# A change to a kernel

A Trainium2 kernel in raw Bass. Each change is traced through the code before it is run; then its result is given, and at the end why.

## The inputs

From the reference program:

~~~python
D_MODEL = 1024
BATCH = 1
SEQ = 256
DEPTH = 1
CHUNK = 64
Q_BLOCK = 128
MIX_WIDTH = D_MODEL
CONV_CH = MIX_WIDTH // 2
CONV_K = 31
N_HEADS = 8
V_HEAD_DIM = (MIX_WIDTH - CONV_CH) // N_HEADS
QK_NOPE_DIM = 64
QK_ROPE_DIM = 32
QK_HEAD_DIM = QK_NOPE_DIM + QK_ROPE_DIM
Q_LORA_RANK = D_MODEL // 4
KV_LORA_RANK = D_MODEL // 8
ROPE_THETA = 10000.0
IN_WIDTH = 2 * CONV_CH + Q_LORA_RANK + KV_LORA_RANK + QK_ROPE_DIM
N_GROUPS = 4
EXPERTS_PER_GROUP = 8
N_EXPERTS = N_GROUPS * EXPERTS_PER_GROUP
TOP_K = 2
D_EXPERT = D_MODEL // 4
EPS = 1e-6
DEPTH_2 = 2
N_MIXERS = 2
N_LRU_LAYERS = (DEPTH_2 + 1) // 2
N_POOL_LAYERS = DEPTH_2 // 2
D_FF = 11 * D_MODEL // 4
D_RNN = 5 * D_MODEL // 4
LRU_HEADS = 16
LRU_HEAD_DIM = D_RNN // LRU_HEADS
CONV_WIDTH = 4
LRU_C = 8.0
POOL_WINDOWS = (2, 4, 8, 16)
POOL_GROUPS = len(POOL_WINDOWS)
POOL_GROUP_DIM = D_MODEL // POOL_GROUPS
PLE_DIM = 256
RMS_EPS = 1e-6
_drawn_inputs = setup_inputs
def setup_inputs(seed=0):
    out = dict(first_inputs(seed))
    for name, value in second_inputs(seed + 1).items():
        if name != "x":
            out[name + "_2"] = value
    return out
def setup_inputs(seed=0):
    import zlib
    import numpy as np
    out = dict(_drawn_inputs(seed))
    spreads = {}
    factors = {'b_ada': 4.516,
     'norm_mix': 8.0,
     'conv_b': 8.0,
     'conv_ln_g': 8.0,
     'conv_ln_b': 8.0,
     'q_a_norm': 8.0,
     'kv_a_norm': 8.0,
     'q_norm': 8.0,
     'k_norm': 8.0,
     'norm_ffn': 7.681,
     'b_group': 8.0,
     'b_expert': 8.0,
     'lru_conv_b_2': 171.584,
     'lru_b_a_2': 200.0,
     'lru_b_x_2': 200.0,
     'pool_b_2': 61.557,
     'ple_norm_2': 175.296,
     'ffn1_norm_2': 8.0,
     'mix_norm_2': 5.638,
     'lru_w_a_2': 46.48,
     'lru_w_x_2': 25.64,
     'lru_a_param_2': 41.112,
     'pool_scale_2': 6.896,
     'ffn2_norm_2': 8.0,
     'lru_w_in_2': 8.0,
     'lru_conv_w_2': 8.0,
     'lru_w_out_2': 8.0,
     'ple_w_gate_2': 2.951}
    for name, (base, spread) in spreads.items():
        noise = np.random.default_rng([zlib.crc32(name.encode()), seed]).standard_normal(out[name].shape)
        drawn = base * np.exp(spread * noise) if base else spread * noise
        out[name] = __import__('jax').numpy.asarray(drawn.astype(out[name].dtype))
    for name, factor in factors.items():
        out[name] = (out[name] * factor).astype(out[name].dtype)
    return out
~~~

## The kernel

This version passes the check below. Parts that the changes do not touch are left out, as marked.

~~~python
from contextlib import ExitStack
import concourse.bass as bass
from concourse import mybir
F32 = mybir.dt.float32
F32R = mybir.dt.float32r
I32 = mybir.dt.int32
ALU = mybir.AluOpType
ACT = mybir.ActivationFunctionType
AX = mybir.AxisListType.X
P = 128
T = 256
TT = T // P
D = 1024
KD = D // P
# ... lines 15 to 27 left out
EXPERTS = GROUPS * PER_GROUP
# ... lines 29 to 34 left out
KR = D_RNN // P
# ... lines 36 to 50 left out
N_PAIRS = EXPERTS // 2 + 4
PER_SET = 4
SETS = N_PAIRS // PER_SET
# ... lines 54 to 65 left out
VEC_B = [("ffn1_norm_2", 16), ("mix_norm_2", 16), ("ffn2_norm_2", 16), ("ple_norm_2", 16),
# ... lines 67 to 73 left out
        self.sem, self.n, self.counts, self.known = sem, 0, {}, False
    def up(self, key=None, by=1):
        self.n += by
        self.counts[key] = self.n
        return by
    def at(self, key):
        return self.counts[key] if self.known else self.counts.get(key, 1)
# ... lines 81 to 87 left out
def weight_stream():
# ... lines 89 to 93 left out
    def units(stage, names, n, index):
        gate, up, down = names
# ... lines 96 to 98 left out
        blocks = [(down, index, k * P, m * P, 1) for m in range(KD) for k in range(n)]
        for j in range(N_DOWN):
            entries.append(((stage, "down", j), blocks[j * PER_LOAD:(j + 1) * PER_LOAD],
# ... lines 102 to 130 left out
def build(nc, a, consts, out):
    ctx = ExitStack()
    with ctx:
# ... lines 134 to 148 left out
        first_unit = E["ffn1_0", "unit", 0]
# ... lines 150 to 156 left out
        xT = sb("xT", [P, KD, T])
        with nc.sbuf_tensor("one_hot", [P, 2, TT, SET], F32R) as one_hot:
            pass
        normed = sb("normed", [P, KR, T])
# ... lines 161 to 166 left out
        with nc.sbuf_tensor("dense_squares", [P, KD, T], F32) as dense_squares:
            pass
        h_hi = sb("h_hi", [P, 2, 2 * T], F32R)
# ... lines 170 to 223 left out
        head, attn, mix, moe = (Stage(signal, n) for n in ("head", "attn", "mix", "moe"))
# ... lines 225 to 229 left out
        ffn = {k: Stage(signal, k) for k in ("ffn1_0", "ffn2_0", "ffn1_1", "ffn2_1")}
# ... lines 231 to 238 left out
        cosT, sinT = normed[:, KD, :], normed[:, KD + 1, :]
# ... lines 240 to 252 left out
        q_sq = normed[:, 0:HEADS, :]
# ... lines 254 to 272 left out
        block_hi, block_lo = (h[:, :, :].rearrange("p a n -> p (a n)") for h in (h_hi, h_lo))
# ... lines 274 to 282 left out
        slot_gate = scratch(N_PAIRS)
# ... lines 284 to 316 left out
        def load_experts(L):
            for e in range(EXPERTS):
                p, b = e // 2, e % 4
                for part in range(3):
# ... lines 321 to 324 left out
                    if p >= 2 and part == 2:
                        L.wait_ge(moe.pe.sem, moe.pe.at(("down", p - 2)))
# ... lines 327 to 329 left out
        def sync_program(L):
            L.dma_start(x_tok, a["x"].rearrange("(t p) d -> p t d", p=P)).then_inc(
                x_in.sem, x_in.up("x", 16))
            for i, (_, _, k, width, _) in enumerate(entries):
                j = i - N_RAW
                if i == E["ffn1_0", "unit", 0]:
                    load_experts(L)
                    L.wait_ge(moe.pe.sem, moe.pe.at(("down", N_PAIRS - 2)))
                if i == E["ffn1_0", "unit", 2]:
                    L.wait_ge(moe.pe.sem, moe.pe.at(("down", N_PAIRS - 1)))
# ... lines 340 to 353 left out
        def tensor_program(T_):
# ... lines 355 to 452 left out
                    last.then_inc(head.pe.sem, head.pe.up(("xT", k // 2)))
            T_.wait_ge(head.act.sem, head.act.at("c"))
            T_.wait_ge(head.dve.sem, head.dve.at(("xT", 0)))
# ... lines 456 to 465 left out
                T_.wait_ge(head.dve.sem, head.dve.at(("xT", g)))
# ... lines 467 to 650 left out
            for t in range(TT):
                dst = bank[1][:, t * 64:t * 64 + NR]
                for k in range(KD):
                    T_.matmul(dst, normed[:, k, t * P:(t + 1) * P], w_route[:, k, :],
# ... lines 655 to 657 left out
            for n in range(4):
# ... lines 659 to 661 left out
                for k in range(4):
                    last = T_.transpose(bank[2 + n][:, k * P:(k + 1) * P],
                                        normed[:, 4 * half + k, t * P:(t + 1) * P], ident)
# ... lines 665 to 728 left out
            def down(p):
# ... lines 730 to 744 left out
                last.then_inc(moe.pe.sem, moe.pe.up(("down", p)))
            def combine(p):
                T_.wait_ge(moe.dve.sem, moe.dve.at(("slot_gate", p)))
                T_.wait_ge(moe.dve.sem, moe.dve.at(("block_lo", p)))
                final = p == N_PAIRS - 1
# ... lines 750 to 771 left out
            for p in range(N_PAIRS):
# ... lines 773 to 783 left out
                down(p)
            combine(N_PAIRS - 1)
            def feed_forward(name, turn=None):
                st = ffn[name]
# ... lines 788 to 814 left out
                for m in range(KD):
                    if m >= 2:
                        T_.wait_ge(st.dve.sem, st.dve.at(("xT", m - 2)))
                    for k in range(N_FF):
                        j, n = divmod(m * N_FF + k, PER_LOAD)
                        i = E[name, "down", j]
# ... lines 821 to 829 left out
                    if m < KD - 1:
                        last.then_inc(st.pe.sem, st.pe.up(("down", m)))
# ... lines 832 to 841 left out
            def embedding(layer):
                st, name, before = ple[layer], f"ple_{layer}", ffn[f"ffn2_{layer}"]
                T_.wait_ge(before.dve.sem, before.dve.at(("p_lo", 1)))
                T_.wait_ge(before.dve.sem, before.dve.at(("xT", KD - 1)))
# ... lines 846 to 856 left out
            feed_forward("ffn1_0")
# ... lines 858 to 904 left out
            feed_forward("ffn2_0", lambda: turn_p(0, ffn["ffn2_0"]))
# ... lines 906 to 941 left out
            feed_forward("ffn2_1", lambda: turn_p(1, ffn["ffn2_1"]))
# ... lines 943 to 948 left out
            for t in range(TT):
                for half in range(2):
                    b = 1 + 2 * t + half
                    for k in range(4):
                        last = T_.transpose(bank[b][:, k * P:(k + 1) * P],
                                            normed[:, 4 * half + k, t * P:(t + 1) * P], ident)
                    last.then_inc(st.pe.sem, st.pe.up(("y", t, half)))
        def scalar_program(S):
# ... lines 957 to 976 left out
            def square(st, src, k, n=KD, key="x"):
                S.activation(squares_of(st)[:, k, :], src[:, k, :], ACT.Square).then_inc(
                    st.act.sem, st.act.up((key, "sq", k)))
            def hi(st, key, k, src):
                S.activation(a_hi[:, k, :], src, ACT.Copy).then_inc(st.act.sem,
                                                                    st.act.up((key, k)))
# ... lines 983 to 997 left out
            for k in range(KD):
                if k % 2 == 0:
                    S.wait_ge(head.dve.sem, head.dve.at(("xT", k // 2)))
                square(head, xT, k)
# ... lines 1002 to 1011 left out
            for k in range(KD):
                S.wait_ge(head.dve.sem, head.dve.at(("h", k)))
                hi(head, "h_hi", k, normed[:, k, :])
# ... lines 1015 to 1095 left out
            for j in range(HEADS // 2):
                S.wait_ge(attn.dve.sem, attn.dve.at(("y", j)))
                hi(attn, "y_hi", KC + j, normed[:, KC + j, :])
# ... lines 1099 to 1101 left out
            for c in range(KC):
# ... lines 1103 to 1105 left out
                square(mix, conv, c, KC, "conv")
            root(mix, "conv")
            for c in range(KC):
# ... lines 1109 to 1114 left out
                hi(mix, "y_hi", c, conv[:, c, :])
            ahead(("out", 2))
            ahead(("out", 3))
            for k in range(KD):
                S.wait_ge(mix.dve.sem, mix.dve.at(("xT", k)))
                if k == 0:
                    S.wait_ge(mix.pe.sem, mix.pe.at(("conv", "sum")))
                square(mix, xT, k)
# ... lines 1123 to 1140 left out
            for p in range(N_PAIRS):
# ... lines 1142 to 1145 left out
                    moe.act.sem, moe.act.up(("silu", p)))
                S.wait_ge(moe.pe.sem, moe.pe.at(("hidden_t", p)))
                if p >= 2:
                    S.wait_ge(moe.pe.sem, moe.pe.at(("down", p - 2)))
                S.activation(hidden_t[p % 2], pair(0)[:, 0, :].rearrange("p (k n) -> p k n", k=2),
                             ACT.Copy).then_inc(moe.act.sem, moe.act.up(("hidden_t", p)))
                if p == N_PAIRS - 1:
                    splits(E["ffn1_0", "unit", 1])
                g, k = p // PER_SET + 1, 2 * (p % PER_SET)
                if g < SETS:
                    copy_chosen(g, k, 0)
                S.wait_ge(moe.pe.sem, moe.pe.at(("down", p)))
                S.wait_ge(moe.dve.sem, moe.dve.at(("slot_gate", p)))
                if p:
                    S.wait_ge(moe.pe.sem, moe.pe.at(("combined", p - 1)))
                for half in range(2):
                    S.activation(block_hi[:, half * 512:(half + 1) * 512], bank[2 + half][:, :],
                                 ACT.Copy, scale=slot_gate[:, p:p + 1]).then_inc(
                        moe.act.sem, moe.act.up(("block_hi", p, half)))
            def scaled_split(st, k, free):
                square(st, xT, k)
                S.wait_ge(st.dve.sem, st.dve.at(("h", k)))
                if k == 0:
                    free()
                hi(st, "h_hi", k, normed[:, k, :])
            def scaled_splits(st, wait_x, free):
                for k in range(KD):
                    wait_x(k)
                    scaled_split(st, k, free)
            def feed_forward(name, then, turn=None):
                st = ffn[name]
                ahead((name, "unit", 0))
                root(st, "x")
                for u in range(N_FF):
                    h, b = hid[:, u % 2, :].rearrange("p (c t) -> p c t", c=2), 2 * (u % 3)
                    S.wait_ge(w_used.sem, w_used.at(E[name, "unit", u]))
                    if u >= 2:
                        S.wait_ge(st.dve.sem, st.dve.at(("hid_lo", u - 2)))
                    S.activation(h, psum[:, b:b + 2, T:2 * T], ACT.Copy).then_inc(
                        st.act.sem, st.act.up(("copied", u)))
                    if u < N_FF - 2:
                        splits(E[name, "unit", u] + 1 + AHEAD)
                    S.wait_ge(st.dve.sem, st.dve.at(("scaled", u)))
                    S.activation(h[:, 0, :], h[:, 0, :], ACT.Silu).then_inc(
                        st.act.sem, st.act.up(("silu", u)))
                    S.wait_ge(st.dve.sem, st.dve.at(("hid", u)))
                    S.activation(h_all[:, u, 0:T], h[:, 0, :], ACT.Copy).then_inc(
                        st.act.sem, st.act.up(("hid_hi", u)))
                for m in range(KD):
                    if m == 0:
                        splits(E[name, "down", 0] + AHEAD)
                    if m < KD - 1:
                        S.wait_ge(st.pe.sem, st.pe.at(("down", m)))
                    else:
                        S.wait_ge(w_used.sem, w_used.at(E[name, "down", N_DOWN - 1]))
                    if m < 2:
                        S.wait_ge(st.dve.sem, st.dve.at(("hid_lo", N_FF - 2 + m)))
                    else:
                        S.wait_ge(st.dve.sem, st.dve.at(("xT", m - 2)))
                    S.activation(hid[:, m % 2, 0:T], bank[6 + m % 2][:, T:2 * T], ACT.Copy,
                                 scale=0.5).then_inc(st.act.sem, st.act.up(("half", m)))
                    S.wait_ge(st.dve.sem, st.dve.at(("xT", m)))
                    then(m)
                    splits(E[name, "down", 0] + (m + 1) * N_FF // PER_LOAD + AHEAD)
                    if m == 4 and turn:
                        turn()
            def turn_p(st):
                for k in range(2):
                    S.wait_ge(st.dve.sem, st.dve.at("pT"))
                    hi(st, "p_hi", KD + k, pT[:, k, :])
            def embedding(layer):
                st, name = ple[layer], f"ple_{layer}"
                ahead((name, "gate", 0))
                ahead((name, "gate", 2))
                root(st, "x")
                for j in range(4):
                    if j == 3:
                        ahead((name, "gate", 3))
                    g = sg[:, 2 * j:2 * j + 2, :]
                    S.wait_ge(st.dve.sem, st.dve.at(("gate", j)))
                    S.activation(g, g, ACT.Sigmoid).then_inc(st.act.sem, st.act.up(("gate", j)))
            def last_unit(name):
                return lambda: S.wait_ge(w_used.sem, w_used.at(E[name, "unit", N_FF - 1]))
            scaled_splits(ffn["ffn1_0"], lambda k: S.wait_ge(moe.dve.sem, moe.dve.at(("xT", k))),
                          lambda: S.wait_ge(moe.pe.sem, moe.pe.at(("down", N_PAIRS - 1))))
            feed_forward("ffn1_0", lambda m: scaled_split(lru, m, last_unit("ffn1_0")))
            S.dma_start(arena[:, 0:2 * KR * BAND], a["bands"]).then_inc(band_in.sem,
                                                                       band_in.up("all", 16))
            S.wait_ge(lru.dve.sem, lru.dve.at("abs"))
            S.activation(lru_e, lru_e, ACT.Exp, scale=-1.0).then_inc(lru.act.sem,
                                                                     lru.act.up("exp"))
            def gelu_pair(j):
                g = lru_gelu[:, 2 * j:2 * j + 2, :]
                w = hid[:, j % 2, :].rearrange("p (c t) -> p c t", c=2)
                S.wait_ge(lru.dve.sem, lru.dve.at(("evac", 5 + j)))
                if j >= 2:
                    S.wait_ge(lru.dve.sem, lru.dve.at(("gelu", j - 2)))
                S.activation(w, g, ACT.Square).then_inc(lru.act.sem, lru.act.up(("g_sq", j)))
                S.wait_ge(lru.act.sem, lru.act.at(("g_sq", j)))
                S.activation(w, w, ACT.Copy, scale=0.044715, bias=1.0).then_inc(
                    lru.act.sem, lru.act.up(("g_poly", j)))
                S.wait_ge(lru.dve.sem, lru.dve.at(("g_cube", j)))
                S.activation(w, w, ACT.Tanh, scale=0.7978845608028654).then_inc(
                    lru.act.sem, lru.act.up(("tanh", j)))
            def scan_gates(half):
                for c in range(half * HALF, (half + 1) * HALF):
                    bk = pair(gate_bank[c])
                    S.wait_ge(lru.pe.sem,
                              lru.pe.at(("gates", min(c + 1, (half + 1) * HALF - 1))))
                    S.activation(normed[:, c, :], bk[:, 0, :], ACT.Sigmoid,
                                 bias=col("lru_b_a_2", c)).then_inc(lru.act.sem,
                                                                    lru.act.up(("r", c)))
                    S.activation(i_of[:, c, :], bk[:, 1, :], ACT.Sigmoid,
                                 bias=col("lru_b_x_2", c)).then_inc(lru.act.sem,
                                                                    lru.act.up(("ig", c)))
            def scan_half(half):
                chunks = range(half * HALF, (half + 1) * HALF)
                rt = normed[:, half * HALF:(half + 1) * HALF, :]
                S.wait_ge(lru.act.sem, lru.act.at(("ig", KR - 1)))
                for c in chunks:
                    S.activation(a_of[:, c, :], normed[:, c, :], ACT.Exp,
                                 scale=log_rate[:, c:c + 1])
                    S.activation(i_of[:, c, :], normed[:, c, :], ACT.Tanh,
                                 scale=lru_z[:, c:c + 1]).then_inc(lru.act.sem,
                                                                   lru.act.up(("th", c)))
                    S.wait_ge(lru.act.sem, lru.act.at(("th", c)))
                    S.activation(normed[:, c, :], a_of[:, c, :], ACT.Square).then_inc(
                        lru.act.sem, lru.act.up(("a_sq", c)))
                S.wait_ge(lru.dve.sem, lru.dve.at(("mult", chunks[-1])))
                S.activation(rt, rt, ACT.Sqrt).then_inc(lru.act.sem, lru.act.up(("root", half)))
                for c in chunks:
                    S.wait_ge(lru.dve.sem, lru.dve.at(("y", c)))
                    if c == 0:
                        S.wait_ge(w_used.sem, w_used.at(E["lru_in", 9]))
                    hi(lru, "y_hi", c, lru_gelu[:, c, :])
            ahead(("lru_in", 0))
            ahead(("lru_in", 2))
            root(lru, "x")
            ahead(("lru_in", 3))
            ahead(("lru_in", 4))
            ahead(("lru_in", 5))
            gelu_pair(0)
            ahead(("lru_in", 6))
            scan_gates(0)
            gelu_pair(1)
            ahead(("lru_in", 7))
            gelu_pair(2)
            ahead(("lru_in", 8))
            scan_gates(1)
            gelu_pair(3)
            ahead(("lru_in", 9))
            gelu_pair(4)
            scan_half(0)
            scan_half(1)
            for j in range(KR // 2):
                ahead(("lru_out", j))
            scaled_splits(ffn["ffn2_0"], lambda k: S.wait_ge(lru.dve.sem, lru.dve.at(("xT", k))),
                          lambda: S.wait_ge(w_used.sem, w_used.at(E["lru_out", KR // 2 - 1])))
            feed_forward("ffn2_0", lambda m: scaled_split(ple[0], m, last_unit("ffn2_0")),
                         lambda: turn_p(ffn["ffn2_0"]))
            embedding(0)
            scaled_splits(ffn["ffn1_1"],
                          lambda k: S.wait_ge(ple[0].dve.sem, ple[0].dve.at(("xT", k // 2))),
                          lambda: S.wait_ge(w_used.sem, w_used.at(E["ple_0", "gate", 3])))
            feed_forward("ffn1_1", lambda m: scaled_split(pool_mix, m, last_unit("ffn1_1")))
            root(pool_mix, "x")
            ahead("pool_w")
            S.wait_ge(pool_mix.dve.sem, pool_mix.dve.at(("x", "roots")))
# ... lines 1314 to 1322 left out
            scaled_splits(ffn["ffn2_1"],
                          lambda k: S.wait_ge(pool_mix.dve.sem, pool_mix.dve.at(("xT", k))),
                          lambda: S.wait_ge(w_used.sem, w_used.at(E["pool_w"])))
            feed_forward("ffn2_1", lambda m: scaled_split(ple[1], m, last_unit("ffn2_1")),
                         lambda: turn_p(ffn["ffn2_1"]))
            embedding(1)
            for k in range(KD):
                S.wait_ge(ple[1].dve.sem, ple[1].dve.at(("xT", k // 2)))
                square(tail, xT, k)
# ... lines 1332 to 1338 left out
        def vector_program(V):
# ... lines 1340 to 1408 left out
                V.wait_ge(head.pe.sem, head.pe.at(("xT", j)))
                V.tensor_copy(xT[:, 2 * j:2 * j + 2, :], pair(1 + j)).then_inc(
                    d.sem, d.up(("xT", j)))
# ... lines 1412 to 1414 left out
            for k in range(0, KD, 2):
                V.tensor_tensor(normed[:, k:k + 2, :], xT[:, k:k + 2, :], rstd2,
                                ALU.mult).then_inc(d.sem, d.up(("normed", k)))
# ... lines 1418 to 1445 left out
            for k in range(KD + 1):
                if k < KD:
                    V.tensor_scalar(normed[:, k, :], normed[:, k, :], gmod[:, 0, k:k + 1],
                                    mod[:, k:k + 1], ALU.mult, ALU.add).then_inc(
                        d.sem, d.up(("h", k)))
                if k:
                    lo(head, "h_lo", k - 1, normed[:, k - 1, :], "h_hi")
# ... lines 1453 to 1507 left out
            for j in range(HEADS // 2):
# ... lines 1509 to 1523 left out
                V.tensor_tensor(q_sq[0:QK, 2 * j:2 * j + 2, :], pair(b2)[0:QK],
                                normed[0:QK, KD + 1:KD + 2, :].to_broadcast([QK, 2, T]),
# ... lines 1526 to 1560 left out
            for j in range(HEADS // 2):
                V.wait_ge(attn.pe.sem, attn.pe.at(("y", j)))
                V.tensor_copy(normed[:, KC + j, :], pair(1 + j)[:, 0, :]).then_inc(
                    d.sem, d.up(("y", j)))
                lo(attn, "y_lo", KC + j, normed[:, KC + j, :], "y_hi")
# ... lines 1566 to 1596 left out
                                           ALU.mult, ALU.add).then_inc(d.sem, d.up(("xT", m)))
# ... lines 1598 to 1601 left out
            for k in range(KD):
                V.scalar_tensor_tensor(normed[:, k, :], xT[:, k, :], gmod[:, 1, k:k + 1], rstd,
                                       ALU.mult, ALU.mult).then_inc(d.sem, d.up(("scaled2", k)))
            for k in range(KD):
                V.wait_ge(d.sem, d.at(("scaled2", k)))
                V.tensor_scalar(normed[:, k, :], normed[:, k, :],
# ... lines 1608 to 1693 left out
                step(V.tensor_scalar(index_f, index_f, float(P), row_no, ALU.mult, ALU.add))
                step(V.tensor_copy(index_i[:, :], index_f), "index")
                step(V.tensor_scalar(first_e, first_e, float(SLOTS), -float(SLOTS), ALU.mult,
                                     ALU.add))
                for t in range(TT):
                    V.tensor_tensor(pr[:, t, :], rank[:, t, :], first_e, ALU.add).then_inc(
                        d.sem, d.up())
                step(V.tensor_scalar(scr, rank, MARK + SLOTS, None, ALU.is_ge))
                step(V.tensor_tensor(pr, pr, scr, ALU.mult))
                for hot, spot_ in ((hot1, spot1), (hot2, spot2)):
                    step(V.tensor_tensor(hot, hot, pr, ALU.mult))
                    step(V.tensor_reduce(spot_, hot, AX, ALU.add))
            def spread_others(g):
                gated, hot = gated_hot[g % 2], one_hot[:, g % 2]
                V.wait_ge(moe.pe.sem, moe.pe.at(("hot_t", PER_SET * (g - 1) - 1)))
                for t in range(TT):
                    step(V.tensor_scalar(gated[:, t, :], slot_no, spot1[:, t, :], gate1[:, t, :],
                                         ALU.is_equal, ALU.mult))
                    step(V.tensor_scalar(spare[:, 0:2, :].rearrange("p a n -> p a n"), slot_no.rearrange(
                        "p (a n) -> p a n", a=2), spot2[:, t, :], gate2[:, t, :], ALU.is_equal,
                        ALU.mult))
                    step(V.tensor_tensor(gated[:, t, :].rearrange("p (a n) -> p a n", a=2),
                                         gated[:, t, :].rearrange("p (a n) -> p a n", a=2), spare,
                                         ALU.add), ("gated", g))
                V.wait_ge(moe.pe.sem, moe.pe.at(("chosen", g - 2, KD - 1)))
                V.tensor_scalar(hot, gated, 0.0, None, ALU.is_gt).then_inc(d.sem, d.up(("hot", g)))
            def copy_chosen(g, k, b):
                V.wait_ge(moe.pe.sem, moe.pe.at(("chosen", g, k)))
                if k == 1 and g >= 2:
                    V.wait_ge(moe.pe.sem, moe.pe.at(("gate_up", PER_SET * (g - 1) - 1)))
                V.tensor_copy(chosen[g % 2][:, k, :], bank[b][:, :]).then_inc(
                    d.sem, d.up(("chosen", g, k)))
            for n in range(4):
                V.wait_ge(moe.act.sem, moe.act.at(("h2_hi", n)))
                at = slice(n % 2 * 512, (n % 2 + 1) * 512)
                V.tensor_tensor(h2_lo[:, n // 2, at], bank[2 + n][:, :],
                                h2_hi[:, n // 2, at].bitcast(F32), ALU.subtract).then_inc(
                    d.sem, d.up(("h2_lo", n)))
            spread_set(0)
            place_others()
            for k in range(1, KD, 2):
                copy_chosen(0, k, k % 4)
            spread_set(1)
            for p in range(N_PAIRS):
                V.wait_ge(moe.pe.sem, moe.pe.at(("hot_t", p)))
                if p >= 2:
                    V.wait_ge(moe.pe.sem, moe.pe.at(("combined", p - 2)))
                V.tensor_scalar(turned_hot[p % 2], pair(1)[:, 0, :], 0.0, None, ALU.is_gt).then_inc(
                    d.sem, d.up())
                V.tensor_reduce(slot_gate[:, p:p + 1], pair(1)[:, 0, :], AX, ALU.max).then_inc(
                    d.sem, d.up(("slot_gate", p)))
                V.wait_ge(moe.act.sem, moe.act.at(("silu", p)))
                V.tensor_tensor(hidden[p % 2], hidden[p % 2], bank[0][:, 2 * P:4 * P],
                                ALU.mult).then_inc(d.sem, d.up(("hidden", p)))
                if p == N_PAIRS - 1:
                    splits(E["ffn1_0", "unit", 1])
                g, k = p // PER_SET + 1, 2 * (p % PER_SET)
                if g < SETS:
                    copy_chosen(g, k + 1, 1)
                V.wait_ge(d.sem, d.n)
                for half in range(2):
                    V.wait_ge(moe.act.sem, moe.act.at(("block_hi", p, half)))
                    if p and half == 0:
                        V.wait_ge(moe.pe.sem, moe.pe.at(("combined", p - 1)))
                    at = slice(half * 512, (half + 1) * 512)
                    V.scalar_tensor_tensor(block_lo[:, at], bank[2 + half][:, :],
                                           slot_gate[:, p:p + 1], block_hi[:, at].bitcast(F32),
                                           ALU.mult, ALU.subtract).then_inc(
                        d.sem, d.up(("block_lo", p)))
                if p % PER_SET == PER_SET - 1 and g + 1 < SETS:
                    if g + 1 < LAST_SET:
                        spread_set(g + 1)
                    else:
                        spread_others(g + 1)
            def add_banks(st, key, factor):
                for m in range(KD):
                    if m < 6:
                        V.wait_ge(st.pe.sem, st.pe.at((key, m // 2)))
                    else:
                        V.wait_ge(w_used.sem, w_used.at(E[key]))
# ... lines 1774 to 1784 stand in the diff
                if k:
                    lo(st, "h_lo", k - 1, normed[:, k - 1, :], "h_hi")
                if k == KD - 1:
                    lo(st, "h_lo", k, normed[:, k, :], "h_hi")
            def scaled_splits(st, wait_x, gain):
                for k in range(KD):
                    wait_x(k)
                    scaled_split(st, k, gain)
            def gain_of(name, layer):
                return lambda k: col(name, layer * KD + k)
            def feed_forward(name, then, turn=None):
                st, d = ffn[name], ffn[name].dve
                def add(u):
                    h, b = hid[:, u % 2, :].rearrange("p (c t) -> p c t", c=2), 2 * (u % 3)
                    V.wait_ge(st.act.sem, st.act.at(("copied", u)))
                    V.tensor_tensor(h, psum[:, b:b + 2, 0:T], h, ALU.add).then_inc(
                        d.sem, d.up(("added", u)))
                def hidden_lo(u):
                    V.wait_ge(st.act.sem, st.act.at(("hid_hi", u)))
                    V.tensor_tensor(h_all[:, u, T:2 * T], hid[:, u % 2, 0:T],
                                    h_all[:, u, 0:T].bitcast(F32), ALU.subtract).then_inc(
                        d.sem, d.up(("hid_lo", u)))
                ahead((name, "unit", 0))
                sum_squares_start(st, "x", KD, 6)
                add(0)
                sum_squares_end(st, "x", 7)
                for u in range(N_FF):
                    h = hid[:, u % 2, :].rearrange("p (c t) -> p c t", c=2)
                    if u:
                        hidden_lo(u - 1)
                        add(u)
                    V.wait_ge(d.sem, d.n)
                    V.tensor_tensor(h, h, rstd2, ALU.mult).then_inc(d.sem, d.up(("scaled", u)))
                    if u < N_FF - 2:
                        splits(E[name, "unit", u] + 1 + AHEAD)
                    V.wait_ge(st.act.sem, st.act.at(("silu", u)))
                    V.wait_ge(d.sem, d.n)
                    V.tensor_tensor(h[:, 0, :], h[:, 0, :], h[:, 1, :], ALU.mult).then_inc(
                        d.sem, d.up(("hid", u)))
                hidden_lo(N_FF - 1)
                for m in range(KD):
                    if m == 0:
                        splits(E[name, "down", 0] + AHEAD)
                    V.wait_ge(st.act.sem, st.act.at(("half", m)))
                    V.scalar_tensor_tensor(xT[:, m, :], bank[6 + m % 2][:, 0:T], 0.5, xT[:, m, :],
                                           ALU.mult, ALU.add).then_inc(d.sem, d.up())
                    V.wait_ge(d.sem, d.n)
                    V.tensor_tensor(xT[:, m, :], xT[:, m, :], hid[:, m % 2, 0:T],
                                    ALU.add).then_inc(d.sem, d.up(("xT", m)))
                    V.wait_ge(d.sem, d.n)
                    then(m)
                    splits(E[name, "down", 0] + (m + 1) * N_FF // PER_LOAD + AHEAD)
                    if m == 4 and turn:
                        turn()
            def turn_p(st):
                V.wait_ge(st.pe.sem, st.pe.at("pT"))
                V.tensor_copy(pT, pair(2)).then_inc(st.dve.sem, st.dve.up("pT"))
                for k in range(2):
                    lo(st, "p_lo", KD + k, pT[:, k, :], "p_hi")
                st.dve.counts["p_lo", 1] = st.dve.n
            def embedding(layer):
                st, name, before = ple[layer], f"ple_{layer}", ffn[f"ffn2_{layer}"]
                d = st.dve
                ahead((name, "gate", 0))
                sum_squares_start(st, "x", KD, 3)
                ahead((name, "gate", 2))
                sum_squares_end(st, "x", 3)
                def start(j):
                    V.wait_ge(w_used.sem, w_used.at(E[name, "gate", max(j, 1)]))
                    V.wait_ge(d.sem, d.n)
                    V.tensor_tensor(sg[:, 2 * j:2 * j + 2, :], pair(j), rstd2,
                                    ALU.mult).then_inc(d.sem, d.up(("gate", j)))
                def end(j):
                    g, x2 = sg[:, 2 * j:2 * j + 2, :], xT[:, 2 * j:2 * j + 2, :]
                    V.wait_ge(st.act.sem, st.act.at(("gate", j)))
                    if j < 3:
                        V.wait_ge(st.pe.sem, st.pe.at(((name, "proj"), j)))
                    else:
                        V.wait_ge(w_used.sem, w_used.at(E[name, "proj"]))
                    V.tensor_tensor(g, g, pair(4 + j), ALU.mult).then_inc(d.sem,
                                                                          d.up(("proj", j)))
                    V.wait_ge(d.sem, d.n)
                    V.tensor_tensor(x2, x2, g, ALU.add).then_inc(d.sem, d.up(("xT", j)))
                for j in range(4):
                    if j == 3:
                        ahead((name, "gate", 3))
                    start(j)
# ... lines 1872 to 1879 stand in the diff
            def chain(ins, key=None):
                ins.then_inc(lru.dve.sem, lru.dve.up(key))
                V.wait_ge(lru.dve.sem, lru.dve.n)
            chain(V.tensor_scalar(lru_v, param, -1.0, None, ALU.mult))
            chain(V.tensor_tensor(lru_e, lru_v, param, ALU.max), "abs")
            V.wait_ge(lru.act.sem, lru.act.at("exp"))
            chain(V.tensor_scalar(lru_z, lru_e, 2.0, None, ALU.add))
            chain(V.reciprocal(lru_z, lru_z))
            chain(V.tensor_tensor(lru_z, lru_z, lru_e, ALU.mult))
            chain(V.tensor_tensor(lru_z2, lru_z, lru_z, ALU.mult))
            chain(V.tensor_scalar(log_rate, lru_z2, 1.0 / 17, 1.0 / 15, ALU.mult, ALU.add))
            for n in (13, 11, 9, 7, 5, 3, 1):
                chain(V.tensor_tensor(log_rate, log_rate, lru_z2, ALU.mult))
                chain(V.tensor_scalar(log_rate, log_rate, 1.0 / n, None, ALU.add))
            chain(V.tensor_tensor(log_rate, log_rate, lru_z, ALU.mult))
            chain(V.tensor_scalar(lru_v, lru_v, 0.0, None, ALU.max))
            chain(V.scalar_tensor_tensor(log_rate, log_rate, 2.0, lru_v, ALU.mult, ALU.add))
            chain(V.tensor_scalar(lru_z, log_rate, LRU_C, None, ALU.mult))
            chain(V.tensor_scalar(log_rate, log_rate, -LRU_C, None, ALU.mult), "rates")
            def evacuate(n, b, dst, key):
                V.wait_ge(w_used.sem, w_used.at(E["lru_in", key]))
                V.tensor_tensor(dst, pair(b), rstd2, ALU.mult).then_inc(d.sem, d.up(("evac", n)))
            def convolve(c):
                V.wait_ge(d.sem, d.n)
                V.tensor_scalar(lru_xc[:, c, :], normed[:, c, :], col("lru_conv_w_2", 3 * KR + c),
                                col("lru_conv_b_2", c), ALU.mult, ALU.add).then_inc(
                    d.sem, d.up(("conv", c)))
                for k in range(3):
                    shift = 3 - k
                    V.wait_ge(d.sem, d.n)
                    V.scalar_tensor_tensor(
                        lru_xc[:, c, shift:], normed[:, c, 0:T - shift],
                        col("lru_conv_w_2", k * KR + c), lru_xc[:, c, shift:],
                        ALU.mult, ALU.add).then_inc(d.sem, d.up(("conv", c)))
            def gelu_cube(j):
                w = hid[:, j % 2, :].rearrange("p (c t) -> p c t", c=2)
                V.wait_ge(lru.act.sem, lru.act.at(("g_poly", j)))
                V.tensor_tensor(w, w, lru_gelu[:, 2 * j:2 * j + 2, :], ALU.mult).then_inc(
                    d.sem, d.up(("g_cube", j)))
            def gelu_end(j):
                g = lru_gelu[:, 2 * j:2 * j + 2, :]
                w = hid[:, j % 2, :].rearrange("p (c t) -> p c t", c=2)
                V.wait_ge(lru.act.sem, lru.act.at(("tanh", j)))
                V.scalar_tensor_tensor(g, w, 1.0, g, ALU.add, ALU.mult).then_inc(
                    d.sem, d.up(("gelu", j)))
            def scan_gates(half):
                for c in range(half * HALF, (half + 1) * HALF):
                    V.wait_ge(lru.act.sem, lru.act.at(("ig", c)))
                    V.tensor_tensor(lru_xc[:, c, :], lru_xc[:, c, :], i_of[:, c, :],
                                    ALU.mult).then_inc(d.sem, d.up(("gated", c)))
            def scan_half(half):
                chunks = range(half * HALF, (half + 1) * HALF)
                for c in chunks:
                    V.wait_ge(lru.act.sem, lru.act.at(("a_sq", c)))
                    V.scalar_tensor_tensor(normed[:, c, :], normed[:, c, :], 1.0, i_of[:, c, :],
                                           ALU.add, ALU.mult).then_inc(d.sem, d.up(("mult", c)))
                V.wait_ge(lru.act.sem, lru.act.at(("root", half)))
                for c in chunks:
                    V.tensor_tensor(lru_xc[:, c, :], lru_xc[:, c, :], normed[:, c, :],
                                    ALU.mult).then_inc(d.sem, d.up())
                    V.wait_ge(d.sem, d.n)
                    V.tensor_tensor_scan(normed[:, c, :], a_of[:, c, :], lru_xc[:, c, :],
                                         0.0, ALU.mult, ALU.add).then_inc(d.sem, d.up())
                    V.wait_ge(d.sem, d.n)
                    V.scalar_tensor_tensor(lru_gelu[:, c, :], lru_gelu[:, c, :], 0.5,
                                           normed[:, c, :], ALU.mult, ALU.mult).then_inc(
                        d.sem, d.up(("y", c)))
                    if c > chunks[0]:
                        lo(lru, "y_lo", c - 1, lru_gelu[:, c - 1, :], "y_hi")
                lo(lru, "y_lo", c, lru_gelu[:, c, :], "y_hi")
            ahead(("lru_in", 0))
            sum_squares_start(lru, "x", KD, 3)
            ahead(("lru_in", 2))
            sum_squares_end(lru, "x", 3)
            V.wait_ge(d.sem, d.n)
            evacuate(0, 0, normed[:, 0:2, :], 1)
            evacuate(1, 1, normed[:, 2:4, :], 1)
            convolve(0)
            convolve(1)
            evacuate(2, 2, normed[:, 4:6, :], 2)
# ... lines 1960 to 1962 left out
            evacuate(3, 3, normed[:, 6:8, :], 3)
            ahead(("lru_in", 4))
            convolve(4)
            evacuate(4, 0, normed[:, 8:10, :], 4)
# ... lines 1967 to 1998 left out
            scaled_splits(ffn["ffn2_0"], lambda k: V.wait_ge(lru.dve.sem, lru.dve.at(("xT", k))),
                          gain_of("ffn2_norm_2", 0))
            feed_forward("ffn2_0", lambda m: scaled_split(ple[0], m, gain_of("ple_norm_2", 0)),
                         lambda: turn_p(ffn["ffn2_0"]))
            embedding(0)
            scaled_splits(ffn["ffn1_1"],
                          lambda k: V.wait_ge(ple[0].dve.sem, ple[0].dve.at(("xT", k // 2))),
                          gain_of("ffn1_norm_2", 1))
            feed_forward("ffn1_1", lambda m: scaled_split(pool_mix, m, gain_of("mix_norm_2", 1)))
# ... lines 2008 to 2024 left out
                    d.sem, d.up(("xT", k)))
                V.wait_ge(d.sem, d.n)
            scaled_splits(ffn["ffn2_1"],
                          pooled, gain_of("ffn2_norm_2", 1))
            feed_forward("ffn2_1", lambda m: scaled_split(ple[1], m, gain_of("ple_norm_2", 1)),
                         lambda: turn_p(ffn["ffn2_1"]))
# ... lines 2031 to 2034 left out
            for k in range(KD):
                V.scalar_tensor_tensor(normed[:, k, :], xT[:, k, :], col("final_norm_2", k), rstd,
                                       ALU.mult, ALU.mult).then_inc(tail.dve.sem,
                                                                    tail.dve.up(("y", k)))
        def gpsimd_program(G):
# ... lines 2040 to 2077 left out
            for j in range(HEADS // 2):
# ... lines 2079 to 2082 left out
                G.tensor_tensor(qj, qj, normed[0:QK, KD:KD + 1, :].to_broadcast([QK, 2, T]),
# ... lines 2084 to 2091 left out
            for b in range(EXPERTS, 2 * N_PAIRS):
                G.wait_ge(moe.pe.sem, moe.pe.at(("down", b // 2 - 2)))
# ... lines 2094 to 2102 left out
            add_squares(ffn["ffn1_0"])
            add_squares(lru)
            add_squares(ffn["ffn2_0"])
            load_p(0, ffn["ffn2_0"])
            add_squares(ple[0])
            add_squares(ffn["ffn1_1"])
            st = pool_mix
            G.wait_ge(ple[0].dve.sem, ple[0].dve.at(("xT", 3)))
# ... lines 2111 to 2122 left out
            add_squares(ffn["ffn2_1"])
            load_p(1, ffn["ffn2_1"])
# ... lines 2125 to 2168 left out
        at = 0
# ... lines 2170 to 2178 left out
def expert_rows(inputs):
    import numpy as np
    gate, up, down = (np.asarray(inputs[n]).reshape((EXPERTS,) + np.shape(inputs[n])[-2:])
                      for n in ("w_gate_e", "w_up_e", "w_down_e"))
    both = np.concatenate([gate, up], axis=2).reshape(EXPERTS, KD, P, 2 * CW)
    down = down.reshape(EXPERTS, 2, P, D)
    return np.concatenate([both.transpose(0, 2, 1, 3).reshape(EXPERTS * P, 2 * SLOT),
                           down.transpose(0, 2, 1, 3).reshape(EXPERTS * P, SLOT)], axis=1)
# ... lines 2187 to 2233 left out
        at = 0
# ... lines 2235 to 2256 left out
~~~

## The check

Each version is built for the chip and then run in the instruction-level simulator with its race detector on. The run must end, and the outputs must be finite and agree with the reference within bounds. A version can fail by a data race, a semaphore race, a deadlock, NaN or inf, wrong values, a read of memory that it has not written, or a refusal by the build. The simulator fills memory that was never written with NaN and refuses most reads of bytes that still belong to an earlier tile.

## Change 1, to the kernel above

~~~diff
--- before.py
+++ after.py
@@ -1774,11 +1774,12 @@
                     V.scalar_tensor_tensor(xT[:, m, :], pair(4 + m // 2)[:, m % 2, :], factor(m),
                                            xT[:, m, :], ALU.mult, ALU.add).then_inc(
                         st.dve.sem, st.dve.up(("xT", m)))
-            for m in range(KD):
+            def add_experts(m):
                 V.wait_ge(moe.pe.sem, moe.pe.at(("y", m // 2)))
                 V.scalar_tensor_tensor(xT[:, m, :], pair(4 + m // 2)[:, m % 2, :],
                                        mod[:, 5 * KD + m:5 * KD + m + 1], xT[:, m, :], ALU.mult,
-                                       ALU.add).then_inc(d.sem, d.up(("xT", m)))
+                                       ALU.add).then_inc(moe.dve.sem, moe.dve.up(("xT", m)))
+                V.wait_ge(moe.dve.sem, moe.dve.n)
             def scaled_split(st, k, gain):
                 V.tensor_scalar(normed[:, k, :], xT[:, k, :], gain(k), None, ALU.mult).then_inc(
                     st.dve.sem, st.dve.up(("h", k)))
@@ -1872,8 +1873,7 @@
                     if j:
                         end(j - 1)
                 end(3)
-            scaled_splits(ffn["ffn1_0"], lambda k: V.wait_ge(moe.dve.sem, moe.dve.at(("xT", k))),
-                          gain_of("ffn1_norm_2", 0))
+            scaled_splits(ffn["ffn1_0"], add_experts, gain_of("ffn1_norm_2", 0))
             feed_forward("ffn1_0", lambda m: scaled_split(lru, m, gain_of("mix_norm_2", 0)))
             d = lru.dve
             param = cols_of("lru_a_param_2", KR)
~~~

### Trace

1. The hunks.
 - Hunk 1: the loop `for m in range(KD)` becomes `add_experts(m)`. It touches `xT[:, m, :]`, PSUM `pair(4 + m // 2)[:, m % 2, :]` and `mod`. Its increment is named `moe.dve`, and it gains a wait on `moe.dve.n`.
 - Hunk 2: `scaled_splits(ffn["ffn1_0"], ...)` on the vector queue calls `add_experts` instead of waiting on `("xT", k)`. The eight adds now alternate with the `scaled_split` calls.

2. Is the counter the same? The scalar program waits on `moe.dve.at(("xT", k))`, so the old `d` at that place served as `moe.dve`. The new increments number in the same order, m = 0 to 7, one each. Between them `scaled_split` raises only `ffn["ffn1_0"].dve` keys. Closed by `moe.dve.up(("xT", m))`.

3. Is the read-after-write on the vector queue covered? For m = 0 the add writes `xT[:, 0, :]`, then `V.tensor_scalar(normed[:, k, :], xT[:, k, :], ...)` reads it. The Trainium skill's VectorE page says the drain does not make this safe without a semaphore. `V.wait_ge(moe.dve.sem, moe.dve.n)` closes it. The operands are the old ones: one PSUM input, SBUF scalars and SBUF output, so legality is unchanged.

4. Can the new order deadlock? Vector at k = 1 does add 1, `h` 1, then `lo` 0, which uses `h_hi` 0. Scalar at k = 0 waits xT 0, squares, waits `h` 0, waits `("down", N_PAIRS - 1)`, then issues `hi` 0. None of these needs a later vector step. At k = 7 vector needs `y` 3, which PE issues in `combine(N_PAIRS - 1)` before `feed_forward("ffn1_0")`. No cycle appears in the printed lines.

5. What ordering did the old loop give? Before, vector passed y 0, 0, 1, 1, 2, 2, 3, 3 before issuing any `h`. So `h` 0 implied y 3, the end of the final combine. Now `h` 0 implies only y 0, `h` 1 only y 0, `h` 2 and `h` 3 only y 1, `h` 4 and `h` 5 only y 2. Whatever is ordered only by `h` 0 to `h` 5 loses the guarantee.

6. Does the `normed` write at k = 0 meet a reader? `one_hot` is allocated and released just before `normed`, so they share bytes. Its PE uses are the `chosen` products, which precede the last pairs' gate, up and down work. Final combine needs the turned hot tile and blocks instead. No conflict is shown.

7. What does scalar write early? `square` writes `squares_of(st)[:, k, :]`. `dense_squares` is [P, 8, 256] fp32, 8 KiB per partition, declared in a `with ... pass` immediately before `h_hi = sb("h_hi", [P, 2, 2 * T], F32R)`. It is released, so `h_hi` (4 KiB) takes its first bytes. `block_hi` is `h_hi` flattened to 1024 columns. Dense chunk k, for k = 0 to 3, is therefore `block_hi` columns 256k to 256k + 255. The body of `squares_of` is left out; the name and the stage point to `dense_squares` for `ffn1_0`.

8. Who reads `block_hi` late? The last combine does: eight 128-column pieces, m = 0 to 7, fill `pair(4 + m // 2)[:, m % 2, :]`, with a signal per m // 2. Its matmul lines are left out, but the shapes give piece m at columns 128m.
 - Square 0 covers m = 0, 1 and follows y 0: safe, before and after.
 - Square 1 covers columns 256 to 511, m = 2, 3, whose reads end at y 1. Its chain is xT 1 (y 0), `h` 0 (y 0) and the `down` wait, which precedes the final combine. Nothing gives y 1.
 - Squares 2 and 3 cover m = 4 to 7, finished at y 2 and y 3; they hold only y 1.
 - Squares 4 to 7 would fall past `h_hi`; if `h_lo` follows, they hold y 2, y 2, y 3, y 3 against pieces of y 0 to y 3, which suffices.

9. Did the old code cover square 1? Yes: scalar reaches it after `S.wait_ge(st.dve.sem, st.dve.at(("h", k)))` for k = 0, which then implied y 3. The hoisting removed that hidden guard, and `free()` names only `down`, not `y`.

10. PSUM: each add waits for its own y, and two adds share one bank after its signal. First units need every `h_lo`, including chunk 7, after add 7. The interleaving of units is left out, so this stays unjudged.

11. Forecast: an unordered write by scalar square 1 over `block_hi` pieces the PE may still be reading in the final combine. A detector should report this before values are compared. The remaining doubt is the unseen `squares_of` and combine lines.

Verdict before the run: it fails with a data race (chance of passing: 19 in 100).

### Result

The version failed with a data race.

~~~text
RaceCondition: Single-core race (core 0)
WRITE(dense_squares) without proper synchronization with prior op READ(h_hi) which is PE instruction #1990, but this WRITE is only synchronized with PE instructions through #1989.
Prior Instruction I-3261 :  PE Matmult out=[dt.float32@psum_set+2560:[[4096, 128], [1, 256]]] in=[dt.float32r@a_both_set+4352:[[5120, 128], [1, 256]], dt.float32r@h_hi_set+256:[[1024, 128], [1, 128]]] start_tensor_calc=False stop_tensor_calc=False tile_size=(128, 128) tile_position=(0, 0) 
Current Instruction I-10020 : ACT Activation wait:S[moe_dve]>=203 out=[dt.float32@dense_squares_set+256:[[2048, 128], [1, 256]]] in=[dt.float32@xT_set+256:[[2048, 128], [1, 256]], 0, 1, 0] func=ActivationFunctionType.Square  update:S[ffn1_0_act]++1
~~~

## Trying a fix

Step 8 found this fault: the scalar write at dense_squares +256 is square 1, PE #1990 reads h_hi +256 for piece 2, and the cover through #1989 ends at y 0. Square k, k = 0 to 3, needs its own y k; add k supplies only y k // 2.

~~~diff
--- before.py
+++ after.py
@@ -1227,5 +1227,8 @@
             def last_unit(name):
                 return lambda: S.wait_ge(w_used.sem, w_used.at(E[name, "unit", N_FF - 1]))
-            scaled_splits(ffn["ffn1_0"], lambda k: S.wait_ge(moe.dve.sem, moe.dve.at(("xT", k))),
+            def experts_added(k):
+                S.wait_ge(moe.pe.sem, moe.pe.at(("y", min(k, KD // 2 - 1))))
+                S.wait_ge(moe.dve.sem, moe.dve.at(("xT", k)))
+            scaled_splits(ffn["ffn1_0"], experts_added,
                           lambda: S.wait_ge(moe.pe.sem, moe.pe.at(("down", N_PAIRS - 1))))
             feed_forward("ffn1_0", lambda m: scaled_split(lru, m, last_unit("ffn1_0")))
~~~

Squares 0 to 3 now follow y 0 to y 3, which end the reads of their own columns, and every later square follows y 3. The vector adds stay interleaved. A deadlock would need the final combine to wait for a split, which is unlikely. The remaining risk is a PSUM bank reused before adds 2 to 7; unit 2 likely waits for weight splits that follow them. Chance of passing: 84 in 100.

The patched version passed the check.

The run confirms that the patched version has no race that the check finds and that the added waits do not deadlock; it was not run on a chip. The patch cures the fault: squares 1, 2 and 3 now follow the PE's reads of their own columns, while the adds stay interleaved. At k = 0 and k = 4 to 7 the wait adds no order. The forecast's deadlock and unit 2 remarks rest on left-out lines.

## Why change 1 failed

A write to bytes that one tensor takes over from another must be ordered after their last reader, here the final combine's matmuls. The rule comes from the code and the message. Before the change, the vector queue passed all eight `y` waits before it issued `h` 0, so the scalar queue's wait for `h` 0 protected every square after the first. The Trainium skill's architecture page calls engines independent and unsynced access a real hazard, so a chip could also corrupt the combine; not run there.

The trace in hindsight. Step 8 decided it, with steps 5 and 9, which hold. Step 7 took the target of `squares_of` from names, and step 8 took the piece columns from shapes; the message settles both for chunk 1 and m = 2.

Step 10's "First units need every `h_lo`" rested on left-out lines; the patched version passed with no PSUM race reported, but the claim itself stays unread. The placement of `h_lo` is also unsettled.

Squares 2 and 3, also named in step 8, are a likely second instance, which no run reported alone. The patched version's waits for y 2 and y 3 cover them.

To carry over. When a loop that waited for every producer signal is interleaved with its consumers, check which other engines relied on an increment issued after the loop to imply the last signal, especially where a scratch buffer reuses bytes that the producer still reads.
